# A change to a kernel

A Trainium2 kernel in raw Bass. Each change is traced through the code before it is run; then its result is given, and at the end why.

## The inputs

From the reference program:

~~~python
D_MODEL = 1024
BATCH = 1
SEQ = 256
DEPTH = 2
DEC_BATCH = 8
DEC_SEQ = 1
PAST_LEN = 2048
PAGE_SIZE = 128
MIX_WIDTH = D_MODEL
HG_WIDTH = MIX_WIDTH // 2
HG_HEADS = 4
HG_DK = HG_WIDTH // HG_HEADS
HG_DV = HG_WIDTH // HG_HEADS
HG_CHUNK = 64
LRU_WIDTH = MIX_WIDTH - HG_WIDTH
LRU_BLOCKS = 8
LRU_BW = LRU_WIDTH // LRU_BLOCKS
LRU_C = 8.0
CONV_K = 4
IN_WIDTH = 4 * HG_WIDTH + 2 * LRU_WIDTH
D_FF = 2816
N_EXPERTS = 8
TOP_K = 2
D_FF_EXPERT = 3584
N_DENSE = (DEPTH + 1) // 2
N_MOE = DEPTH // 2
EPS = 1e-6
kernel_name = 'hymba_style_hgrn2_rglru_decoder_step'
_drawn_inputs = setup_inputs
def setup_inputs(seed: int = 0) -> dict:
    key = jax.random.key(seed)
    ks = jax.random.split(key, 32)
    f32 = jnp.float32
    def nrm(k, shape, scale):
        return jax.random.normal(k, shape, f32) * scale
    u = jax.random.uniform(ks[15], (DEPTH, LRU_WIDTH), f32, 0.9, 0.999)
    a0 = u ** (1.0 / LRU_C)
    return {
        'x_prompt': nrm(ks[0], (BATCH, SEQ, D_MODEL), 1.0),
        'x_sample': nrm(ks[1], (DEC_BATCH, DEC_SEQ, D_MODEL), 1.0),
        'state_hgrn': nrm(ks[2], (DEPTH, DEC_BATCH, HG_HEADS, HG_DK, HG_DV), 0.3),
        'state_lru': nrm(ks[3], (DEPTH, DEC_BATCH, LRU_WIDTH), 0.5),
        'state_conv': nrm(ks[4], (DEPTH, DEC_BATCH, CONV_K - 1, LRU_WIDTH), 1.0),
        'norm1_g': 1.0 + nrm(ks[5], (DEPTH, D_MODEL), 0.02),
        'w_in': nrm(ks[6], (DEPTH, D_MODEL, IN_WIDTH), D_MODEL ** -0.5),
        'lower_bounds': nrm(ks[7], (DEPTH, HG_WIDTH), 1.0),
        'hg_norm_g': 1.0 + nrm(ks[8], (DEPTH, HG_WIDTH), 0.02),
        'conv_w': nrm(ks[9], (DEPTH, CONV_K, LRU_WIDTH), CONV_K ** -0.5),
        'conv_b': nrm(ks[10], (DEPTH, LRU_WIDTH), 0.01),
        'w_ra': nrm(ks[11], (DEPTH, LRU_BLOCKS, LRU_BW, LRU_BW), LRU_BW ** -0.5),
        'b_ra': nrm(ks[12], (DEPTH, LRU_WIDTH), 0.01),
        'w_ix': nrm(ks[13], (DEPTH, LRU_BLOCKS, LRU_BW, LRU_BW), LRU_BW ** -0.5),
        'b_ix': nrm(ks[14], (DEPTH, LRU_WIDTH), 0.01),
        'lru_lambda': jnp.log(a0) - jnp.log1p(-a0),
        'w_out': nrm(ks[16], (DEPTH, MIX_WIDTH, D_MODEL), MIX_WIDTH ** -0.5),
        'norm2_g': 1.0 + nrm(ks[17], (DEPTH, D_MODEL), 0.02),
        'ffn_w1': nrm(ks[18], (N_DENSE, D_MODEL, D_FF), D_MODEL ** -0.5),
        'ffn_w3': nrm(ks[19], (N_DENSE, D_MODEL, D_FF), D_MODEL ** -0.5),
        'ffn_w2': nrm(ks[20], (N_DENSE, D_FF, D_MODEL), D_FF ** -0.5),
        'router_w': nrm(ks[21], (N_MOE, D_MODEL, N_EXPERTS), D_MODEL ** -0.5),
        'moe_w1': nrm(ks[22], (N_MOE, N_EXPERTS, D_MODEL, D_FF_EXPERT), D_MODEL ** -0.5),
        'moe_w3': nrm(ks[23], (N_MOE, N_EXPERTS, D_MODEL, D_FF_EXPERT), D_MODEL ** -0.5),
        'moe_w2': nrm(ks[24], (N_MOE, N_EXPERTS, D_FF_EXPERT, D_MODEL), D_FF_EXPERT ** -0.5),
        'final_norm_g': 1.0 + nrm(ks[25], (D_MODEL,), 0.02),
    }
def setup_inputs(seed=0):
    import zlib
    import numpy as np
    out = dict(_drawn_inputs(seed))
    spreads = {}
    factors = {'hg_norm_g': 3.025, 'b_ra': 26.184, 'b_ix': 17.41, 'final_norm_g': 7.863}
    for name, (base, spread) in spreads.items():
        noise = np.random.default_rng([zlib.crc32(name.encode()), seed]).standard_normal(out[name].shape)
        drawn = base * np.exp(spread * noise) if base else spread * noise
        out[name] = __import__('jax').numpy.asarray(drawn.astype(out[name].dtype))
    for name, factor in factors.items():
        out[name] = (out[name] * factor).astype(out[name].dtype)
    return out
~~~

## The kernel

This version passes the check below. Parts that the changes do not touch are left out, as marked.

~~~python
import concourse.bass as bass
from concourse import mybir
from contextlib import ExitStack
F32 = mybir.dt.float32
F32R = mybir.dt.float32r
I32 = mybir.dt.int32
ALU = mybir.AluOpType
ACT = mybir.ActivationFunctionType
AX = mybir.AxisListType
D, P = 1024, 128
DC = D // P
DEPTH = 2
NPROMPT, NSAMPLE = 256, 8
T = NPROMPT + NSAMPLE
HEADS = 4
TAPS = 4
D_FF, D_FFE, EXPERTS = 2816, 3584, 8
EPS = 1e-6
MERGE_ORDER = [4, 5, 6, 7, 0, 1, 2, 3]
SLOTS = P
PRODUCTS = 17
START = 1
GATE_BANK = [2, 3, 5]
TURN_BANK = [2, 3, 5, 6]
STATES_FIRST = 2
NORM_BANK = [4, 4, 0, 4, 4]
TINY, LN_TINY = 1e-19, -43.74911676688687
TOKEN_TILES = [(0, 0, 128), (1, 128, 128), (2, 256, 8)]
RAW, SPLIT = 6, 3
EARLY = [1, 2]
LEVEL_LAG = SPLIT + 4
UNIT = 2048
IN_UNITS, OUT_UNITS = 12, 4
FF_STEPS = D_FF // 256
EX_STEPS = D_FFE // 512
IN_BASE = [0, IN_UNITS + OUT_UNITS + 3 * FF_STEPS]
OUT_BASE = [b + IN_UNITS for b in IN_BASE]
FF_BASE = OUT_BASE[0] + OUT_UNITS
EX_BASE = OUT_BASE[1] + OUT_UNITS
EX_UNITS = 6 * EX_STEPS
IN_COLS = [512, 0, 1024, 2048, 2560, 1536]
V_N1, V_N2, V_NF, V_LB, V_HG, V_CW, V_CB, V_RA, V_IX, V_LAM, V_ROWS = (
    0, 16, 32, 40, 48, 56, 88, 96, 104, 112, 120)
V_SLRU, V_SCONV, V_COLS = 128, 192, 384
O_LRUP, O_CONVP, O_LRUS, O_XRS, O_COLS = 0, 4, 16, 48, 80
def trunk(nc, x_prompt, x_sample, state_hgrn, state_lru, state_conv, norm1_g, w_in, lower_bounds,
# ... lines 47 to 51 left out
    with ctx:
        base0 = (nc.sbuf_base + 31) // 32 * 32
        slab_bytes = (nc.sbuf_usable_end - base0 - 64) // 32 * 32
        ctx.enter_context(nc.sbuf_tensor("slab", [P, slab_bytes // 4], F32))
        places = {}
        def at(name, offset, shape, dt=F32):
            size = 4
            for n in shape:
                size *= n
            assert offset % 32 == 0 and offset + size <= slab_bytes, (name, offset, size)
            places[name] = offset + (size + 31) // 32 * 32
            return nc.alloc_sbuf_tensor_at(name, [P] + list(shape), dt, offset=base0 + offset)
        def end(name):
            return places[name]
# ... lines 66 to 73 left out
        before = at("before", end("iota"), [P])
# ... lines 75 to 79 left out
        HH = end("small")
# ... lines 81 to 83 left out
        WORK = end("h_lo")
        zq = at("zq", WORK, [HEADS, T])
        zf = at("zf", end("zq"), [HEADS, T])
        zv = at("zv", end("zf"), [HEADS, T])
        zg = at("zg", end("zv"), [HEADS, T])
# ... lines 89 to 99 left out
        v_diag = [at("v_diag0", end("v_tok"), [2, HEADS, P], F32R),
                  at("v_diag1", end("key"), [2, HEADS, P], F32R)]
        xc = at("xc", end("k_tok"), [HEADS, T])
        heads = lev[0]
        m_hi = at("m_hi", places["lev0"], [DC, T], F32R)
        m_lo = at("m_lo", places["lev2"], [DC, T], F32R)
        s_fin = at("s_fin", end("xc"), [HEADS, P])
        outs = at("outs", end("s_fin"), [O_COLS])
        outs_t = at("outs_t", end("outs"), [P])
# ... lines 109 to 133 left out
        ps = ctx.enter_context(nc.psum_tensor("ps", [P, 8, 512], F32))
# ... lines 135 to 144 left out
        def sem(name):
            names[name] = ctx.enter_context(nc.semaphore(name))
            return names[name]
# ... lines 148 to 159 left out
        z_done, z_free = sem("z_done"), sem("z_free")
        f_sig, q_sig, g_sig, gelu_in, gelu_sig = (sem("f_sig"), sem("q_sig"), sem("g_sig"),
                                                  sem("gelu_in"), sem("gelu_sig"))
        f_ready, q_ready, cum_ready = sem("f_ready"), sem("q_ready"), sem("cum_ready")
        gelu_ready, vs_high, vs_split = sem("gelu_ready"), sem("vs_high"), sem("vs_split")
        qf_ready, qk_done, st_read = sem("qf_ready"), sem("qk_done"), sem("st_read")
        clamp_ready, ln_ready = sem("clamp_ready"), sem("ln_ready")
        lev_in, lev_exp, lev_ready = sem("lev_in"), sem("lev_exp"), sem("lev_ready")
        sc_done, sc_taken = sem("sc_done"), sem("sc_taken")
        v_turned, v_ready = sem("v_turned"), sem("v_ready")
        kd_in, kd_exp, kd_ready, kd_turned, kd_tok_ready = (
# ... lines 171 to 176 left out
        conv_ready, gates_done, gates_ready = (sem("conv_ready"), sem("gates_done"),
                                               sem("gates_ready"))
# ... lines 179 to 201 left out
        def unit_of(base, i=0):
            return base % RAW, base % SPLIT, 16 * (base // RAW + 1) + 16 * i, base + RAW * i
# ... lines 204 to 206 left out
            def load(base, src, i=0, first=False):
                slot, _, _, u = unit_of(base, i)
                if not first:
                    sp.wait_ge(split, u - RAW + 1)
                shape = list(src.shape)
                dst = raw[:, slot, :].rearrange("p (c n) -> p c n", c=shape[1])
                sp.dma_start(dst, src).then_inc(landed[slot], 16)
# ... lines 214 to 217 left out
            def columns(w, n0, n=256):
                return w.rearrange("(c p) n -> p c n", p=P)[:, :, n0:n0 + n]
            def load_in(l):
                for u in range(IN_UNITS):
                    load(IN_BASE[l] + u, columns(w_in[l], IN_COLS[u // 2] + 256 * (u % 2)),
                         first=IN_BASE[l] + u < RAW)
                for u in range(OUT_UNITS):
                    load(OUT_BASE[l] + u, columns(w_out[l], 256 * u))
# ... lines 226 to 245 left out
            def load_up(base, e, n0, i):
                for k, w in enumerate((ew1, ew3)):
                    for half in range(2):
                        load(base + 2 * k + half,
                             w[:, bass.ds(e * DC + 4 * half, 4), bass.ds(n0, 512)], i)
            def load_down(base, e, s, i):
                for half in range(2):
                    load(base + half,
                         ew2[:, bass.ds(e * (4 * EX_STEPS) + s * 4 + 2 * half, 2), :], i)
            def expert(b, e):
                it = (b * EXPERTS + e) * EX_STEPS
                load_up(EX_BASE, e, 0, it)
                with sp.Fori(1, EX_STEPS) as s:
                    load_up(EX_BASE + 4, e, s * 512, it + s - 1)
                    load_down(EX_BASE + 8, e, s - 1, it + s - 1)
                load_down(EX_BASE + 4 + 6 * (EX_STEPS - 1), e, EX_STEPS - 1, it)
# ... lines 262 to 270 left out
        def _(pool):
            steps = [0]
            def link(ins):
                steps[0] += 1
                ins.then_inc(pool_step, 1)
                pool.wait_ge(pool_step, steps[0])
# ... lines 277 to 280 left out
            pool.memset(eps, EPS).then_inc(pool_step, 1)
            steps[0] = 5
            pool.wait_ge(pool_step, 5)
            link(pool.affine_select(out=ident[:, :], in_=ident[:, :], compare_op=ALU.not_equal,
                                    fill=1.0, base=0, pattern=[[-1, P]], channel_multiplier=1))
            pool.affine_select(out=before[:, :], in_=ones[:, :], compare_op=ALU.is_gt, fill=0.0,
                               base=0, pattern=[[1, P]], channel_multiplier=-1
                               ).then_inc(pool_step, 1)
            pool.affine_select(out=valid, in_=valid, compare_op=ALU.is_gt, fill=0.0, base=T,
                               pattern=[[-P, 3]], channel_multiplier=-1).then_inc(pool_step, 1)
            pool.iota(iota[:, :], pattern=[[1, P]], base=0, channel_multiplier=0,
                      allow_small_or_imprecise_dtypes=True).then_inc(pool_step, 1)
            pool.iota(rank, pattern=[[-1, EXPERTS]], base=EXPERTS, channel_multiplier=0,
                      allow_small_or_imprecise_dtypes=True).then_inc(pool_step, 1)
            pool.iota(xor_st[:, 0, :], pattern=[[0, P]], base=0, channel_multiplier=1
                      ).then_inc(pool_step, 1)
            pool.iota(xor_st[:, 1, :], pattern=[[1, P]], base=0, channel_multiplier=0
                      ).then_inc(pool_step, 1)
            steps[0] += 6
            pool.wait_ge(pool_step, steps[0])
            pool.sem_inc(consts, 1)
            for l in range(DEPTH):
                for k, w in enumerate((w_ra, w_ix)):
                    for half in range(2):
                        rows = slice(64 * half, 64 * half + 64)
                        pool.dma_start(gate_w[rows, l, k, :, rows],
                                       w[l].rearrange("(j two) c d -> two c j d", two=2)[half]
                                       ).then_inc(gw_landed, 16)
            pool.dma_start(rw[:, :, :], router_w[0].rearrange("(c p) e -> p c e", p=P)
                           ).then_inc(rw_landed, 16)
            pool.dma_start(conv_sample[:, :, 0:2, :], state_conv[:, :, 1:3, :]
                           ).then_inc(rows_stored, 16)
            for l in range(DEPTH):
                pool.wait_ge(cum_ready, l + 1)
                for k in range(8):
                    half = 1 << k
                    if k >= 3:
                        pool.wait_ge(sc_done, PRODUCTS * l + (2 * (k - 3) + 4))
                    parts = lambda a: a[:, :, 0:NPROMPT].rearrange(
                        "p h (n two m) -> p h n two m", two=2, m=half)
                    cv, xv = parts(cum), parts(lev[k % 3])
                    mid = cv[:, :, :, 0, half - 1:half].broadcast_to(
                        [P, HEADS, NPROMPT // (2 * half), half])
                    pool.tensor_tensor(xv[:, :, :, 0, :], mid, cv[:, :, :, 0, :], ALU.subtract
                                       ).then_inc(lev_in, 1)
                    pool.tensor_tensor(xv[:, :, :, 1, :], cv[:, :, :, 1, :], mid, ALU.subtract
                                       ).then_inc(lev_in, 1)
                pool.wait_ge(sc_done, PRODUCTS * l + 14)
                pool.tensor_tensor(lev[2][:, :, 0:NPROMPT],
                                   cum[:, :, NPROMPT - 1:NPROMPT].broadcast_to(
                                       [P, HEADS, NPROMPT]), cum[:, :, 0:NPROMPT], ALU.subtract
                                   ).then_inc(kd_in, 1)
                pool.wait_ge(z_free, 4 + 24 * l + 20)
                link(pool.tensor_tensor(zf[:, :, :], zr[:, :, :], zr[:, :, :], ALU.mult))
                link(pool.tensor_scalar(zf[:, :, :], zf[:, :, :], 0.044715, 1.0, ALU.mult,
                                        ALU.add))
                pool.tensor_tensor(zf[:, :, :], zf[:, :, :], zr[:, :, :], ALU.mult
                                   ).then_inc(gelu_in, 1)
                pool.wait_ge(gelu_sig, l + 1)
                pool.tensor_tensor(zr[:, :, :], zr[:, :, :], zf[:, :, :], ALU.mult
                                   ).then_inc(gelu_ready, 1)
                pool.wait_ge(st_landed, 16 * (l + 1))
                for b in range(NSAMPLE):
                    pool.wait_ge(st_read, NSAMPLE * l + b + 1)
                    f_b = forget[:, :, NPROMPT + b:NPROMPT + b + 1].broadcast_to([P, HEADS, P])
                    st = hstate[:, HEADS * b:HEADS * (b + 1), :]
                    pool.tensor_tensor(st, st, f_b, ALU.mult).then_inc(st_decayed, 1)
# ... lines 348 to 379 left out
        def _(act):
            steps = [0]
            def link(ins):
                steps[0] += 1
                ins.then_inc(act_step, 1)
                act.wait_ge(act_step, steps[0])
            def hi(base, i=0):
                r, s, lands, u = unit_of(base, i)
                act.wait_ge(landed[r], lands)
                if not isinstance(u, int) or u >= SPLIT:
                    act.wait_ge(used, u - SPLIT + 1)
                act.activation(w_hi[:, s, :], raw[:, r, :], ACT.Copy).then_inc(hi_made, 1)
# ... lines 392 to 406 left out
            def norm(n, chunk_sum, unit=None):
                for c in range(DC):
                    act.wait_ge(x_sum, chunk_sum(c))
                    act.activation(sq[:, c, :], xT[:, c, :], ACT.Square).then_inc(sq_ready, 1)
                if unit is not None:
                    hi(unit)
                act.wait_ge(ssq_done, n + 1)
                act.activation(rstd[:, 0, :], ps[:, NORM_BANK[n], 0:T], ACT.Sqrt, bias=eps,
                               scale=1.0 / D).then_inc(root_done, 1)
            def norm_hi(n):
                if n in (1, 3):
                    act.wait_ge(st_stored, 16 * ((n + 1) // 2))
                for c in range(DC):
                    act.wait_ge(h_full, DC * n + c + 1)
                    act.activation(h_hi[:, c, :], hF[:, c, :], ACT.Copy).then_inc(h_hi_made, 1)
            def z_out(l, n):
# ... lines 423 to 432 left out
                else:
                    dst = (zf, zq, zv, None, zr, zg)[group]
                    act.activation(dst[:, h, :], bank[:, 0:T], ACT.Copy).then_inc(z_free, 1)
            def mixer(l):
                ib, ob = IN_BASE[l], OUT_BASE[l]
                for u in range(IN_UNITS + SPLIT):
# ... lines 439 to 460 left out
                    if u == SPLIT + 3:
                        zs(8)
                        act.activation(xc[:, :, :], zq[:, :, :], ACT.Sigmoid).then_inc(q_sig, 1)
                        act.wait_ge(clamp_ready, l + 1)
                        act.activation(lev[0][:, :, :], lev[0][:, :, :], ACT.Ln
# ... lines 466 to 485 left out
                def gate(n):
                    act.wait_ge(gates_done, 8 * l + n + 1)
                    j = n % 4
                    bias = vecT[:, (V_RA, V_IX)[n // 4] + 4 * l + j:][:, 0:1]
                    act.activation(lev[1 + n // 4][:, j, :], ps[:, GATE_BANK[n % 3], 0:T],
                                   ACT.Sigmoid, bias=bias).then_inc(gates_ready, 1)
# ... lines 492 to 516 left out
                def merge_high(n):
                    c = MERGE_ORDER[n]
                    act.wait_ge(merged, DC * l + n + 1)
                    src = heads[:, c, :] if c < HEADS else xc[:, c - HEADS, :]
                    act.activation(m_hi[:, c, :], src, ACT.Copy).then_inc(m_hi_made, 1)
                act.wait_ge(o_ready, l + 1)
# ... lines 523 to 538 left out
            def ff_act(s, used_w1):
                act.wait_ge(used, used_w1)
                act.wait_ge(ff_g_done, s)
                act.activation(ff_silu[:, :, :], ps[:, 0:2, 0:T], ACT.Silu
                               ).then_inc(ff_silu_done, 1)
            def ff_high(s, parity):
                act.wait_ge(ff_g_done, s + 1)
                act.activation(ff_hi[:, parity, :, :], ff_g[:, :, :], ACT.Copy
                               ).then_inc(ff_hi_done, 1)
# ... lines 548 to 577 left out
            def gather_high(it):
                for half in range(2):
                    act.wait_ge(gathered, it * 4 + (half + 1))
                    act.activation(xg[:, 0, 4 * half:4 * half + 4, :],
                                   ps[:, 5 + half, :].rearrange("p (c n) -> p c n", c=4),
                                   ACT.Copy).then_inc(xg_hi, 1)
            def y_high(it):
                act.wait_ge(y_gated, it * 2 + 2)
                act.wait_ge(spread, START + it * DC)
                act.activation(y_ex[:, 0, :], y_f[:, :], ACT.Copy).then_inc(y_hi, 1)
# ... lines 588 to 598 left out
                    def silu(s, w1_used):
                        act.wait_ge(used, w1_used)
                        act.wait_ge(g_done, START + s)
                        act.activation(ex_silu[:, :], ps[:, 0, :], ACT.Silu
                                       ).then_inc(silu_done, 1)
                    def turned_high(s):
                        act.wait_ge(g_turned, START + s + 1)
                        act.activation(gT[:, 0, :, :].rearrange("p j n -> p (j n)"), ps[:, 2, :],
                                       ACT.Copy).then_inc(gT_hi, 1)
# ... lines 608 to 628 left out
        def _(dve):
            steps = [0]
            def link(ins):
                steps[0] += 1
                ins.then_inc(dve_step, 1)
                dve.wait_ge(dve_step, steps[0])
            def lo(base, i=0):
                r, s, _, u = unit_of(base, i)
                dve.wait_ge(hi_made, u + 1)
                dve.tensor_tensor(w_lo[:, s, :], raw[:, r, :], w_hi[:, s, :].bitcast(F32),
                                  ALU.subtract).then_inc(split, 1)
            def bc(ap, n):
                return ap.broadcast_to([P, HEADS, n])
# ... lines 642 to 693 left out
            def setup_masks():
                dve.wait_ge(consts, 1)
                link(dve.tensor_tensor(xor_st[:, 2, :], xor_st[:, 0, :], xor_st[:, 1, :],
                                       ALU.bitwise_xor))
                link(dve.tensor_tensor(xor_f[:, 0, :], xor_st[:, 2, :], before[:, :], ALU.mult))
                for k in range(7):
                    link(dve.tensor_scalar(xor_f[:, 1, :], xor_f[:, 0, :], float(1 << k), None,
                                           ALU.is_ge))
                    link(dve.scalar_tensor_tensor(out=masks[:, k, :], in0=xor_f[:, 0, :],
                                                  scalar=float(2 << k), in1=xor_f[:, 1, :],
                                                  op0=ALU.is_lt, op1=ALU.mult))
            def mixer(l):
                ib, ob = IN_BASE[l], OUT_BASE[l]
                v = lambda col: vecT[:, col:col + 1]
                dve.wait_ge(x_sum, 8 if l == 0 else 16 + 8 * FF_STEPS)
                link(dve.memset(zx[:, :, 0:3], 0.0))
                def forget_and_key():
                    dve.wait_ge(f_sig, 2 * l + 2)
                    for h in range(HEADS):
                        k = 4 * l + h
                        link(dve.tensor_scalar(key[:, h, :], lev[1][:, h, :], omlb[:, k:k + 1],
                                               None, ALU.mult))
                        link(dve.tensor_scalar(forget[:, h, :], lev[0][:, h, :],
                                               omlb[:, k:k + 1], lbv[:, k:k + 1],
                                               ALU.mult, ALU.add))
                    dve.sem_inc(f_ready, 1)
                    dve.tensor_scalar(lev[0][:, :, :], forget[:, :, :], TINY, None, ALU.max
                                      ).then_inc(clamp_ready, 1)
                    link(dve.tensor_scalar(lev[1][:, :, :], forget[:, :, :], TINY, None,
                                           ALU.is_lt))
                    link(dve.scalar_tensor_tensor(out=lev[1][:, :, :], in0=zf[:, :, :],
                                                  scalar=-LN_TINY, in1=lev[1][:, :, :],
                                                  op0=ALU.add, op1=ALU.mult))
                def log_forget():
                    dve.wait_ge(q_sig, l + 1)
                    dve.tensor_tensor(zq[:, :, :], zq[:, :, :], xc[:, :, :], ALU.mult
                                      ).then_inc(q_ready, 1)
                    dve.wait_ge(ln_ready, l + 1)
                    link(dve.tensor_tensor(lev[0][:, :, :], lev[0][:, :, :], lev[1][:, :, :],
                                           ALU.add))
                    link(dve.memset(lev[1][:, 0, 0:NPROMPT], 1.0))
                    for h in range(HEADS):
                        link(dve.tensor_tensor_scan(cum[:, h, 0:NPROMPT],
                                                    lev[1][:, 0, 0:NPROMPT],
                                                    lev[0][:, h, 0:NPROMPT], 0.0, ALU.mult,
                                                    ALU.add))
                    dve.sem_inc(cum_ready, 1)
                def level_finish(k):
                    half, x = 1 << k, lev[k % 3]
                    parts = lambda a: a[:, :, 0:NPROMPT].rearrange(
                        "p h (n two m) -> p h n two m", two=2, m=half)
                    xv, qv, kv = parts(x), parts(zq), parts(key)
                    dve.wait_ge(lev_exp, 8 * l + k + 1)
                    dve.tensor_tensor(xv[:, :, :, 0, :], xv[:, :, :, 0, :], kv[:, :, :, 0, :],
                                      ALU.mult).then_inc(lev_ready, 1)
                    dve.tensor_tensor(xv[:, :, :, 1, :], xv[:, :, :, 1, :], qv[:, :, :, 1, :],
                                      ALU.mult).then_inc(lev_ready, 1)
                def take(n, c, k):
                    dve.wait_ge(sc_done, PRODUCTS * l + n + 1)
                    bank = ps[:, 4 + n % 4, :].rearrange("p (h t) -> p h t", h=HEADS)
                    if k is None:
                        ins = dve.tensor_tensor(sc[:, c, :, :], bank, bc(ident[:, None, :], P),
                                                ALU.mult)
                    elif k == 7:
                        ins = dve.tensor_copy(sc[:, c, :, :], bank)
                    else:
                        ins = dve.copy_predicated(sc[:, c, :, :], bc(masks[:, k:k + 1, :], P),
                                                  bank)
                    ins.then_inc(sc_taken, 1)
                def conv(j):
                    if j == 0:
                        dve.wait_ge(z_free, 4 + 24 * l + 16)
                    link(dve.tensor_scalar(xc[:, j, 0:NPROMPT], zx[:, j, 0:NPROMPT],
                                           v(V_CW + 16 * l + j), v(V_CB + 4 * l + j),
                                           ALU.mult, ALU.add))
                    for tap in range(1, TAPS):
                        link(dve.scalar_tensor_tensor(
                            out=xc[:, j, 0:NPROMPT], in0=zx[:, j, tap:tap + NPROMPT],
                            scalar=v(V_CW + 16 * l + 4 * tap + j), in1=xc[:, j, 0:NPROMPT],
                            op0=ALU.mult, op1=ALU.add))
                xs = outs[:, O_XRS:O_XRS + 32].rearrange("p (b j) -> p j b", j=HEADS)
                qk = tmp[:, 32:64].rearrange("p (j b) -> p j b", j=4)
                own = tmp[:, 64:96].rearrange("p (j b) -> p j b", j=4)
                xcs, part = xc[:, :, NPROMPT:T], tmp[:, 0:32].rearrange("p (j b) -> p j b", j=4)
                def conv_samples():
                    old = vecT[:, V_SCONV + 96 * l:V_SCONV + 96 * l + 96].rearrange(
                        "p (b t j) -> p t j b", t=3, j=HEADS)
                    for tap in range(TAPS):
                        w = bc(vecT[:, V_CW + 16 * l + 4 * tap:V_CW + 16 * l + 4 * tap + 4, None],
                               8)
                        src = old[:, tap] if tap < 3 else xs
                        link(dve.tensor_tensor(part if tap else xcs, src, w, ALU.mult))
                        if tap:
                            link(dve.tensor_tensor(xcs, xcs, part, ALU.add))
                    link(dve.tensor_tensor(xcs, xcs,
                                           bc(vecT[:, V_CB + 4 * l:V_CB + 4 * l + 4, None], 8),
                                           ALU.add))
                    cp = outs[:, O_CONVP:O_CONVP + 12].rearrange("p (t j) -> p j t", j=HEADS)
                    link(dve.tensor_copy(cp, zx[:, :, NPROMPT:NPROMPT + 3]))
                    dve.sem_inc(conv_ready, 1)
                def sample_queries():
                    dve.wait_ge(q_ready, l + 1)
                    qs, ks = zq[:, :, NPROMPT:T], key[:, :, NPROMPT:T]
                    link(dve.tensor_tensor(qk, qs, ks, ALU.mult))
                    dve.tensor_tensor(qs, qs, forget[:, :, NPROMPT:T], ALU.mult
                                      ).then_inc(qf_ready, 1)
                for u in range(IN_UNITS + SPLIT):
                    if u >= EARLY[l]:
                        lo(ib + u)
                    if l == 0 and u == SPLIT - 1:
                        setup()
                    if l == 0 and u == SPLIT:
                        setup_masks()
                    if l == 0 and u == SPLIT + 2:
                        setup_rates()
                    if u == SPLIT + 1:
                        forget_and_key()
                    if u == SPLIT + 3:
                        log_forget()
                    if u >= LEVEL_LAG:
                        k = u - LEVEL_LAG
                        level_finish(k)
                        if k == 1:
                            take(0, 0, None)
                            take(1, 1, None)
                            dve.wait_ge(sc_taken, PRODUCTS * l + 2)
                        if k >= 1:
                            take(2 * k, 0, k - 1)
                            take(2 * k + 1, 1, k - 1)
                            dve.wait_ge(sc_taken, PRODUCTS * l + 2 * k + 2)
                    if u == 9:
                        sample_queries()
                    if 10 <= u < 14:
                        conv(u - 10)
                    if u == 13:
                        conv_samples()
                x = lev[2][:, :, 0:NPROMPT]
                dve.wait_ge(vs_high, l + 1)
                dve.tensor_tensor(vs[:, 1, :, :], zv[:, :, NPROMPT:T], vs[:, 0, :, :].bitcast(F32),
                                  ALU.subtract).then_inc(vs_split, 1)
                dve.wait_ge(kd_exp, l + 1)
                dve.tensor_tensor(x, x, key[:, :, 0:NPROMPT], ALU.mult).then_inc(kd_ready, 1)
                take(16, 2, 7)
                dve.wait_ge(g_sig, l + 1)
                link(dve.tensor_tensor(zg[:, :, :], zg[:, :, :], cum[:, :, :], ALU.mult))
                dve.wait_ge(gates_ready, 8 * (l + 1))
                link(dve.tensor_tensor(lev[2][:, :, :], lev[2][:, :, :], xc[:, :, :], ALU.mult))
                dve.wait_ge(decay_ready, 8 * (l + 1))
                link(dve.tensor_tensor(cum[:, :, :], lev[1][:, :, :], lev[1][:, :, :], ALU.mult))
                dve.scalar_tensor_tensor(out=zx[:, :, :], in0=cum[:, :, :], scalar=1.0,
                                         in1=zx[:, :, :], op0=ALU.add, op1=ALU.mult
                                         ).then_inc(om_ready, 1)
                def new_state(b):
                    dve.wait_ge(kv_done, NSAMPLE * l + b + 1)
                    dve.wait_ge(st_decayed, NSAMPLE * l + b + 1)
                    for h in range(HEADS):
                        st = hstate[:, HEADS * b + h, :]
                        dve.scalar_tensor_tensor(
                            out=st, in0=ps[:, 5 + b % 3, P * h:P * h + P],
                            scalar=key[:, h, NPROMPT + b:NPROMPT + b + 1], in1=st,
                            op0=ALU.mult, op1=ALU.add).then_inc(st_new, 1)
                dve.wait_ge(om_root, l + 1)
                link(dve.tensor_tensor(lev[2][:, :, :], lev[2][:, :, :], zx[:, :, :], ALU.mult))
                for j in range(HEADS):
                    link(dve.tensor_tensor_scan(xc[:, j, 0:NPROMPT], lev[1][:, j, 0:NPROMPT],
                                                lev[2][:, j, 0:NPROMPT], 0.0, ALU.mult, ALU.add))
                dve.wait_ge(qk_done, l + 1)
                link(dve.tensor_tensor(own, ps[:, 5, 0:HEADS * NSAMPLE].rearrange(
                    "p (j b) -> p j b", j=4), zv[:, :, NPROMPT:T], ALU.mult))
                dve.wait_ge(o_done, l + 1)
                link(dve.tensor_copy(heads[:, :, :], ps[:, 0:4, 0:T]))
                dve.tensor_tensor(heads[:, :, NPROMPT:T], heads[:, :, NPROMPT:T], own, ALU.add
                                  ).then_inc(o_ready, 1)
                h0 = vecT[:, V_SLRU + 32 * l:V_SLRU + 32 * l + 32].rearrange("p (b j) -> p j b",
                                                                            j=HEADS)
                link(dve.tensor_tensor(xcs, h0, lev[1][:, :, NPROMPT:T], ALU.mult))
# ... lines 870 to 872 left out
                dve.tensor_copy(outs[:, O_LRUP:O_LRUP + 4, None],
                                xc[:, :, NPROMPT - 1:NPROMPT]).then_inc(rows_in, 1)
                dve.wait_ge(rows_in, l + 1)
                dve.wait_ge(gelu_ready, l + 1)
                link(dve.tensor_tensor(xc[:, :, :], xc[:, :, :], zr[:, :, :], ALU.mult))
                dve.sem_inc(merged, HEADS)
                def merge_low(n):
                    c = MERGE_ORDER[n]
                    dve.wait_ge(m_hi_made, DC * l + n + 1)
                    src = heads[:, c, :] if c < HEADS else xc[:, c - HEADS, :]
                    dve.tensor_tensor(m_lo[:, c, :], src, m_hi[:, c, :].bitcast(F32),
                                      ALU.subtract).then_inc(m_split, 1)
# ... lines 885 to 913 left out
            def ff_gate(s, parity, w3_used):
                dve.wait_ge(used, w3_used)
                dve.wait_ge(ff_silu_done, s + 1)
                dve.wait_ge(ff_split, s)
                dve.tensor_tensor(ff_g[:, :, :], ff_silu[:, :, :], ps[:, 2:4, 0:T], ALU.mult
                                  ).then_inc(ff_g_done, 1)
                dve.wait_ge(ff_hi_done, s + 1)
                dve.tensor_tensor(ff_lo[:, parity, :, :], ff_g[:, :, :],
                                  ff_hi[:, parity, :, :].bitcast(F32), ALU.subtract
                                  ).then_inc(ff_split, 1)
            def ff_add(tiles, chunks=range(DC)):
                for c in chunks:
                    dve.wait_ge(y_done, tiles + (DC + c + 1))
                    dve.wait_ge(x_sum, tiles + (16 + c - 7))
                    dve.tensor_tensor(xT[:, c, :], xT[:, c, :], ps[:, 4 + c % 4, 0:T], ALU.add
                                      ).then_inc(x_sum, 1)
            def ff_step(i, k, add, first=False):
                b = FF_BASE + 2 + 3 * k
                s = i * 2 + (k + 1)
                lo(b, i)
                ff_gate(s - 1, k, i * RAW + (b if first else b - 1))
                if add:
                    ff_add((s - 2) * DC)
                lo(b + 1, i)
                lo(b + 2, i)
# ... lines 939 to 966 left out
            def turned_tokens_low(n):
                t, half = n // 2, n % 2
                rows = TOKEN_TILES[t][2]
                cols = slice(512 * half, 512 * half + 512)
                dve.wait_ge(ht_hi, n + 1)
                dve.tensor_tensor(h_tok[0:rows, 1, t, cols], ps[0:rows, TURN_BANK[n % 4], :],
                                  h_tok[0:rows, 0, t, cols].bitcast(F32), ALU.subtract
                                  ).then_inc(ht_split, 1)
            def first_best(src, sel, best):
                link(dve.tensor_reduce(best[:, :, 0:1], src, AX.X, ALU.max))
                link(dve.tensor_tensor(E1, src, b3(best), ALU.is_equal))
                link(dve.tensor_tensor(W, E1, rank3, ALU.mult))
                link(dve.tensor_reduce(E1[:, :, 0:1], W, AX.X, ALU.max))
                link(dve.tensor_tensor(sel, W, b3(E1), ALU.is_equal))
# ... lines 981 to 1021 left out
            def make_pick(it, column):
                dve.wait_ge(pickT_done, START + it)
                for t in range(3):
                    dve.tensor_scalar(pick[:, t, :], iota[:, :],
                                      place[:, t, bass.ds(column, 1)], None, ALU.is_equal
                                      ).then_inc(pick_ready, 1)
            def gather_low(it):
                for half in range(2):
                    dve.wait_ge(gathered, it * 4 + (3 + half))
                    dve.tensor_copy(xg[:, 1, 4 * half:4 * half + 4, :],
                                    ps[:, 5 + half, :].rearrange("p (c n) -> p c n", c=4)
                                    ).then_inc(xg_lo, 1)
            def y_gate(it):
                dve.wait_ge(used, it * EX_UNITS + EX_BASE)
                dve.wait_ge(pickT_ready, START + it * 2)
                dve.wait_ge(y_split, START + it)
                for half in range(2):
                    dve.tensor_scalar(y_f[:, 512 * half:512 * half + 512], ps[:, 3 + half, :],
                                      gslot, None, ALU.mult).then_inc(y_gated, 1)
            def y_low(it):
                dve.wait_ge(y_hi, it + 1)
                dve.tensor_tensor(y_ex[:, 1, :], y_f[:, :], y_ex[:, 0, :].bitcast(F32),
                                  ALU.subtract).then_inc(y_split, 1)
            def add(it, c):
                dve.wait_ge(spread, START + it * DC + (c + 1))
                dve.wait_ge(added, START + it * DC + c)
                dve.tensor_tensor(xT[:, c, :], xT[:, c, :], ps[:, 5 + c % 2, 0:T],
                                  ALU.add).then_inc(added, 1)
# ... lines 1050 to 1062 left out
                    def gate(s, w3_used):
                        dve.wait_ge(used, w3_used)
                        dve.wait_ge(silu_done, s + 1)
                        dve.wait_ge(g_turned, START + s)
                        dve.tensor_tensor(ex_g[:, :], ex_silu[:, :], ps[:, 1, :], ALU.mult
                                          ).then_inc(g_done, 1)
                    def turned_low(s):
                        dve.wait_ge(gT_hi, s + 1)
                        dve.tensor_tensor(gT[:, 1, :, :].rearrange("p j n -> p (j n)"),
                                          ps[:, 2, :],
                                          gT[:, 0, :, :].rearrange("p j n -> p (j n)").bitcast(
                                              F32), ALU.subtract).then_inc(gT_split, 1)
# ... lines 1075 to 1117 left out
        def _(pe):
            def mm3(out, l_hi, l_lo, r_hi, r_lo, start, stop):
                pe.matmul(out, l_hi, r_hi, start=start, stop=False)
                pe.matmul(out, l_hi, r_lo, start=False, stop=False)
                return pe.matmul(out, l_lo, r_hi, start=False, stop=stop)
# ... lines 1123 to 1131 left out
            def norm(n):
                for c in range(DC):
                    pe.wait_ge(sq_ready, DC * n + c + 1)
                    ins = pe.matmul(ps[:, NORM_BANK[n], 0:T], ones[:, :], sq[:, c, :], start=(c == 0),
                                    stop=(c == DC - 1))
                ins.then_inc(ssq_done, 1)
            def project(base, j, bank, x_hi=h_hi, x_lo=h_lo, order=range(DC), parts=None):
                _, s, _, _ = unit_of(base)
                wh = w_hi[:, s, :].rearrange("p (c n) -> p c n", c=DC)
                wl = w_lo[:, s, :].rearrange("p (c n) -> p c n", c=DC)
                cols = slice(P * j, P * j + P)
                for n, c in enumerate(order):
                    if parts:
                        pe.wait_ge(parts[0], parts[1] + n + 1)
                    ins = mm3(ps[:, bank, 0:T], wh[:, c, cols], wl[:, c, cols], x_hi[:, c, :],
                              x_lo[:, c, :], n == 0, n == DC - 1)
                return ins
            def mixer(l, norm_n):
                ib, ob = IN_BASE[l], OUT_BASE[l]
                n = 0
                def scores(left, right, c, across=False):
                    nonlocal n
                    if n >= 4:
                        pe.wait_ge(sc_taken, PRODUCTS * l + n - 3)
                    for h in range(HEADS):
                        rc = 1 if across else c
                        ins = pe.matmul(ps[:, 4 + n % 4, P * h:P * h + P],
                                        left[:, h, P * c:P * c + P],
                                        right[:, h, P * rc:P * rc + P], start=True, stop=True)
                    ins.then_inc(sc_done, 1)
                    n += 1
                def level(k):
                    pe.wait_ge(lev_ready, 16 * l + 2 * k + 2)
                    scores(lev[k % 3], lev[k % 3], 0, across=(k == 7))
                    if k < 7:
                        scores(lev[k % 3], lev[k % 3], 1)
                for u in range(IN_UNITS):
                    pe.wait_ge(split, ib + u + 1)
                    for j in range(2):
                        t = 2 * u + j
                        pe.wait_ge(z_free, 24 * l + t + 1)
                        project(ib + u, j, t % 4,
                                parts=(h_split, DC * norm_n) if t == 0 else None
                                ).then_inc(z_done, 1)
                    pe.wait_ge(z_done, 24 * l + t + 1)
                    pe.sem_inc(used, 1)
                    if u == 5:
                        pe.wait_ge(q_ready, l + 1)
                        scores(key, zq, 0)
                        scores(key, zq, 1)
                    if u >= 5:
                        level(u - 5)
                pe.wait_ge(z_free, 4 + 24 * l + 24)
                for c in range(2):
                    for h in range(HEADS):
                        ins = pe.transpose(ps[:, c, P * h:P * h + P],
                                           zv[:, h, P * c:P * c + P], ident[:, :])
                ins.then_inc(v_turned, 1)
                level(7)
                pe.wait_ge(conv_ready, l + 1)
                pe.wait_ge(gw_landed, 16 * 8)
                for n8 in range(8):
                    j = n8 % 4
                    if n8 >= 3:
                        pe.wait_ge(gates_ready, 8 * l + n8 - 2)
                    pe.matmul(ps[:, GATE_BANK[n8 % 3], 0:T], gate_w[:, l, n8 // 4, j, :],
                              xc[:, j, :], start=True, stop=True).then_inc(gates_done, 1)
                    if n8 == 2:
                        pe.wait_ge(kd_ready, l + 1)
                        pe.wait_ge(sc_taken, PRODUCTS * l + 16)
                        for c in range(2):
                            for h in range(HEADS):
                                ins = pe.transpose(ps[:, 6 + c, P * h:P * h + P],
                                                   lev[2][:, h, P * c:P * c + P], ident[:, :])
                        ins.then_inc(kd_turned, 1)
                pe.wait_ge(v_ready, l + 1)
                pe.wait_ge(kd_tok_ready, l + 1)
                pe.wait_ge(sc_taken, PRODUCTS * (l + 1))
                for h in range(HEADS):
                    for c in range(2):
                        ins = pe.matmul(ps[:, 4, P * h:P * h + P], k_tok[:, c, h, :],
                                        v_tok[:, c, h, :], start=(c == 0), stop=(c == 1))
                ins.then_inc(fin_done, 1)
                pe.wait_ge(gates_ready, 8 * (l + 1))
                for h in range(HEADS):
                    pe.matmul(ps[:, h, 0:P], v_tok[:, 0, h, :], sc[:, 0, h, :], start=True,
                              stop=True)
                    pe.matmul(ps[:, h, P:2 * P], v_tok[:, 0, h, :], sc[:, 2, h, :], start=True,
                              stop=False)
                    pe.matmul(ps[:, h, P:2 * P], v_tok[:, 1, h, :], sc[:, 1, h, :], start=False,
                              stop=True)
                pe.wait_ge(qf_ready, l + 1)
                pe.matmul(ps[:, 5, 0:HEADS * NSAMPLE], ones[:, :], tmp[:, 32:64], start=True,
                          stop=True).then_inc(qk_done, 1)
                pe.wait_ge(st_landed, 16 * (l + 1))
                for b in range(NSAMPLE):
                    for h in range(HEADS):
                        col = NPROMPT + b
                        ins = pe.matmul(ps[:, h, col:col + 1], hstate[:, HEADS * b + h, :],
                                        zq[:, h, col:col + 1], start=True, stop=True)
                    ins.then_inc(st_read, 1)
                pe.wait_ge(st_read, NSAMPLE * (l + 1))
                pe.sem_inc(o_done, 1)
                def spread_value(b):
                    pe.wait_ge(diag_ready, 2 * (NSAMPLE * l + b + 1))
                    if b < 3:
                        pe.wait_ge(o_root, l + 1)
                    else:
                        pe.wait_ge(st_new, HEADS * (NSAMPLE * l + b - 2))
                    for part in range(2):
                        ins = pe.matmul(ps[:, 5 + b % 3, :], ones_r[:, :],
                                        v_diag[b % 2][:, part, :, :].rearrange("p h v -> p (h v)"),
                                        start=(part == 0), stop=(part == 1))
                    ins.then_inc(kv_done, 1)
# ... lines 1246 to 1280 left out
            def up(base, i, bank):
                pe.wait_ge(split, i * RAW + (base + 1))
                for j in range(2):
                    ins = project(base, j, bank + j)
                ins.then_inc(used, 1)
# ... lines 1286 to 1322 left out
            def turn_tokens(n):
                t, half = n // 2, n % 2
                _, t0, rows = TOKEN_TILES[t]
                if n >= 4:
                    pe.wait_ge(ht_split, n - 3)
                for c in range(4):
                    ins = pe.transpose(ps[0:rows, TURN_BANK[n % 4], P * c:P * c + P],
                                       hF[:, 4 * half + c, t0:t0 + rows], ident[:, :])
                ins.then_inc(ht_turned, 1)
# ... lines 1332 to 1347 left out
            def gather(it, part):
                pe.wait_ge(pick_ready, it * 3 + 3)
                for half in range(2):
                    if part:
                        pe.wait_ge(xg_hi, it * 2 + (half + 1))
                    for c in range(4):
                        for t in range(3):
                            ins = pe.matmul(ps[:, 5 + half, P * c:P * c + P],
                                            h_tok[:, part, t, (4 * half + c) * P:
                                                  (4 * half + c + 1) * P],
                                            pick[:, t, :], start=(t == 0), stop=(t == 2))
                    ins.then_inc(gathered, 1)
            def scatter(it, c):
                if c == 0:
                    pe.wait_ge(pickT_ready, START + it * 2)
                    pe.wait_ge(y_split, START + it + 1)
                    pe.wait_ge(xg_lo, it * 2 + 2)
                if c >= 2:
                    pe.wait_ge(added, START + it * DC + (c - 1))
                pe.matmul(ps[:, 5 + c % 2, 0:T], y_ex[:, 0, c * P:(c + 1) * P],
                          pickT[:, :], start=True, stop=False)
                pe.matmul(ps[:, 5 + c % 2, 0:T], y_ex[:, 1, c * P:(c + 1) * P],
                          pickT[:, :], start=False, stop=True).then_inc(spread, 1)
# ... lines 1371 to 1377 left out
                    def up_half(base, i, bank, half):
                        _, sl, _, _ = unit_of(base)
                        wh = w_hi[:, sl, :].rearrange("p (c n) -> p c n", c=4)
                        wl = w_lo[:, sl, :].rearrange("p (c n) -> p c n", c=4)
                        pe.wait_ge(split, i * RAW + (base + 1))
                        for c in range(4):
                            k = 4 * half + c
                            ins = mm3(ps[:, bank, :], xg[:, 0, k, :], xg[:, 1, k, :],
                                      wh[:, c, :], wl[:, c, :], k == 0, k == DC - 1)
                        ins.then_inc(used, 1)
                    def turn(s):
                        pe.wait_ge(g_done, START + s + 1)
                        pe.wait_ge(gT_split, START + s)
                        for j in range(4):
                            ins = pe.transpose(ps[:, 2, P * j:P * j + P],
                                               ex_g[:, P * j:P * j + P], ident[:, :])
                        ins.then_inc(g_turned, 1)
# ... lines 1395 to 1474 left out
_INS = ['x_prompt', 'x_sample', 'state_hgrn', 'state_lru', 'state_conv', 'norm1_g', 'w_in',
# ... lines 1476 to 1478 left out
_OUTS = [(1, 256, 1024), (8, 1, 1024), (2, 1, 4, 128, 128), (2, 1, 512), (2, 1, 3, 512),
         (2, 8, 4, 128, 128), (2, 8, 512), (2, 8, 3, 512)]
def kernel(**inputs):
# ... lines 1482 to 1487 left out
    for name in _INS:
        a = _np.ascontiguousarray(inputs[name])
        arrays[f"in_{name}_dram"] = a
        args.append(nc.dram_tensor(f"in_{name}_dram", a.shape, _mybir.dt.from_np(a.dtype),
                                   kind="ExternalInput").ap())
    for i, shape in enumerate(_OUTS):
        args.append(nc.dram_tensor(f"out_{i}_dram", shape, _mybir.dt.float32,
# ... lines 1495 to 1499 left out
~~~

## The check

Each version is built for the chip and then run in the instruction-level simulator with its race detector on. The run must end, and the outputs must be finite and agree with the reference within bounds. A version can fail by a data race, a semaphore race, a deadlock, NaN or inf, wrong values, a read of memory that it has not written, or a refusal by the build. The simulator fills memory that was never written with NaN and refuses most reads of bytes that still belong to an earlier tile. The race detector takes semaphore waits and drains, with what follows from them, as order. Queue order serves between TensorE's matmuls and transposes, except in the row-tile case below; on another engine it does not order a compute instruction's write after an earlier compute instruction's read, whatever the distance. It also counts as data races, when nothing orders them, two engines on one PSUM bank and 32-partition quadrant, reads included; two matmuls from different row tiles of one tiling mode into one bank and quadrant; and two Pool instructions in which different Q7 cores both read or both write the same 16 partitions, the cores being counted from each operand's start partition. A wait on an engine's compute instruction covers its earlier compute instructions. Most reads of SBUF or PSUM bytes last written under another tensor's name are refused, padding included.

## Change 1, to the kernel above

~~~diff
--- before.py
+++ after.py
@@ -791,6 +791,10 @@
                     cp = outs[:, O_CONVP:O_CONVP + 12].rearrange("p (t j) -> p j t", j=HEADS)
                     link(dve.tensor_copy(cp, zx[:, :, NPROMPT:NPROMPT + 3]))
                     dve.sem_inc(conv_ready, 1)
+                def take_level(k):
+                    take(2 * k + 2, 0, k)
+                    take(2 * k + 3, 1, k)
+                    dve.wait_ge(sc_taken, PRODUCTS * l + 2 * k + 4)
                 def sample_queries():
                     dve.wait_ge(q_ready, l + 1)
                     qs, ks = zq[:, :, NPROMPT:T], key[:, :, NPROMPT:T]
@@ -817,10 +821,8 @@
                             take(0, 0, None)
                             take(1, 1, None)
                             dve.wait_ge(sc_taken, PRODUCTS * l + 2)
-                        if k >= 1:
-                            take(2 * k, 0, k - 1)
-                            take(2 * k + 1, 1, k - 1)
-                            dve.wait_ge(sc_taken, PRODUCTS * l + 2 * k + 2)
+                        if k >= 2:
+                            take_level(k - 2)
                     if u == 9:
                         sample_queries()
                     if 10 <= u < 14:
@@ -833,6 +835,7 @@
                                   ALU.subtract).then_inc(vs_split, 1)
                 dve.wait_ge(kd_exp, l + 1)
                 dve.tensor_tensor(x, x, key[:, :, 0:NPROMPT], ALU.mult).then_inc(kd_ready, 1)
+                take_level(6)
                 take(16, 2, 7)
                 dve.wait_ge(g_sig, l + 1)
                 link(dve.tensor_tensor(zg[:, :, :], zg[:, :, :], cum[:, :, :], ALU.mult))
@@ -1179,14 +1182,15 @@
                         pe.wait_ge(q_ready, l + 1)
                         scores(key, zq, 0)
                         scores(key, zq, 1)
-                    if u >= 5:
-                        level(u - 5)
+                    if u >= 6:
+                        level(u - 6)
                 pe.wait_ge(z_free, 4 + 24 * l + 24)
                 for c in range(2):
                     for h in range(HEADS):
                         ins = pe.transpose(ps[:, c, P * h:P * h + P],
                                            zv[:, h, P * c:P * c + P], ident[:, :])
                 ins.then_inc(v_turned, 1)
+                level(6)
                 level(7)
                 pe.wait_ge(conv_ready, l + 1)
                 pe.wait_ge(gw_landed, 16 * 8)
~~~

### Trace

1. The hunks, in order.
 - DVE mixer, new `take_level(k)`: takes n = 2k+2 and 2k+3 (banks `4 + n % 4`) into `sc[:, 0]` and `sc[:, 1]`, then waits `sc_taken` at 17l + 2k + 4.
 - DVE loop: `if k >= 1: take(2 * k, ...)` becomes `if k >= 2: take_level(k - 2)`.
 - DVE after the loop: `take_level(6)` stands after the `kd_ready` product and before `take(16, 2, 7)`.
 - PE loop: `level(u - 5)` from u = 5 becomes `level(u - 6)` from u = 6.
 - PE after the loop: `level(6)` is added between the `v_turned` transposes and `level(7)`.

2. Numbering of products. PE still issues n = 0, 1 at u = 5 through `scores(key, zq, 0)` and `scores(key, zq, 1)`. Level k then gives n = 2k+2 and 2k+3 for k = 0..6, and level 7 gives n = 16. On DVE, `take_level(0)` takes 2, 3 with mask 0. `take_level(3)` takes 8, 9 with mask 3, and `take_level(6)` takes 14, 15 with mask 6. The loop runs k = 0..7, so it calls `take_level` 0..5, and the seventh call follows it. All 17 products are taken once, with the same masks and in the same order. Values on a quiet schedule are therefore unchanged.

3. Do successive writes into `sc` stay ordered? The removed wait was 17l + 2k + 2 after takes 2k and 2k+1. The new one is 17l + 2j + 4 after takes 2j+2 and 2j+3, which also covers both takes. At k = 1 the wait at 2 still follows takes 0 and 1. Two takes within a pair write different `c`. Each later predicated copy into a slot follows a completed one.

4. Can the later schedule form a cycle? First trip: PE u = 6 runs level 0, which needs `lev_ready` 2 from DVE u = 7. There `lo(ib + 7)` needs `hi`, whose `used` wait reaches only to unit 4. Nothing there waits for level 0. DVE k = 2 then waits `sc_done` for n = 2, 3, issued at PE u = 6, before PE needs anything from `take_level(0)`.
 Middle: level 2 at PE u = 8 has n = 6, 7 and waits `sc_taken` 3, 4. These come from `take_level(0)` at DVE k = 2, the same trip that supplies `lev_ready` for level 2.
 Late: level 5 at PE u = 11 has n = 12, 13 and waits `sc_taken` 9, 10, given by `take_level(3)` at k = 5.
 Level 6 waits 11, 12, given by `take_level(4)` at k = 6. Level 7 waits 13, given by the first take of `take_level(5)` at k = 7. That call waits `sc_done` 13, 14, which level 5 supplied. No cycle shows in these lines.

5. Pool's part of the chain. For k >= 3 it waits `sc_done` at 2(k-3)+4, which is level k-3 complete, so `lev[k % 3]` is free. For k = 7 that is 12, level 4, issued at PE u = 10. Level 4's own waits are 7 and 8, met at DVE k = 4 by `take_level(2)`. The `kd_in` instruction waits 14, which is level 5, the last user of `lev[2]`. All are reachable before DVE stops at `kd_exp`. Act's full loop is left out in part; its position between `lev_in` and `lev_exp` is not fully visible, and no cycle can be shown from the printed lines.

6. Does the late `take_level(6)` block? PE must reach level 6 without anything that DVE issues after `kd_ready`. It needs `z_free` (Act), `lev_ready` 14 and `sc_taken` 12, all earlier on DVE. Then `take_level(6)` proceeds, and the PE wait `sc_taken` 17l + 16 at `n8 == 2` is met by it. Level 6 reads `lev[0]`. The printed later write of that storage is the copy to `heads`, behind `o_done`, which PE raises much later.

7. Who else writes the score banks 4..7 after these delayed takes? Product n = 13 uses bank 4 + 13 % 4 = 5; n = 14 uses 6, n = 15 uses 7 and n = 16 uses 4. The kd transposes write banks 6 and 7 behind `sc_taken` 16, which covers takes 14 and 15. The `fin_done` matmuls write bank 4 behind `sc_taken` 17. Bank 5 remains: `GATE_BANK = [2, 3, 5]`, so gate n8 = 2 writes `ps[:, 5, 0:T]`.

8. What orders take 13, which reads bank 5, before gate n8 = 2? The take is the second of `take_level(5)`, issued at DVE k = 7 (u = 14) after both `lev_ready` increments of `level_finish(7)`. Apart from earlier, weaker ones, those of the loop and of level 6, the PE waits ahead of that gate are:
 - level 7's `lev_ready` 16l + 16, met by `level_finish(7)`, which precedes the take;
 - level 7's `pe.wait_ge(sc_taken, PRODUCTS * l + n - 3)` with n = 16, that is 13, which counts takes 0..12 only;
 - `conv_ready`, raised at u = 13 in `conv_samples()`, one trip before k = 7;
 - `gw_landed`, from DMA, and the `z_free` wait before the transposes, from Act's evacuations.
 The gate has `gates_ready` waits only for n8 >= 3. The wait `sc_taken` 16 stands inside `if n8 == 2:` after the gate matmul has been issued. None of these covers take 13.

9. Could the older order have come from a line now moved? Before the change, takes 12 and 13 stood at k = 6, followed by a DVE wait on their `sc_taken` count, and `level_finish(7)` came after. Its `lev_ready` increment thus carried take 13 to PE. After the change take 13 stands behind `level_finish(7)`, and that path is gone.

10. Is the overlap a real conflict? Take 13 is a `copy_predicated` reading all 512 columns of bank 5 on 128 partitions. Gate n8 = 2 is a TensorE matmul with `start=True` writing columns 0..263 on 128 partitions. The Trainium skill, in its PSUM page, says two engines on the same bank and quadrant at once raise a collision and must be guarded by semaphore. Here the bytes overlap as well. With take 12 finished and take 13 just begun, PE may pass 13, run level 7 and gates 0 and 1, then write bank 5. A late take could even read gate data, but the missing order alone is enough for the detector.

11. Weighing. The sums, masks, buffer reuse and the remaining bank guards close, and no deadlock appears in the printed lines. The unordered pair in bank 5, take 13 against gate n8 = 2, arises first in layer 0 and again in layer 1. The detector works from waits, so luck in timing does not hide it. The forecast is a data race on a PSUM bank.

Verdict before the run: it fails with a data race (chance of passing: 4 in 100).

### Result

The version failed with a data race.

~~~text
PsumBankConflict: PSUM bank conflict (core 0): PE WRITE(ps) and the earlier DVE READ(ps) both use PSUM bank 5, partitions 0-31, and nothing orders them: the earlier instruction is DVE instruction #172 and engine PE is only synchronized with DVE instructions through #171.
Prior Instruction I-1868 : DVE CopyPredicated wait:S[sc_done]>=14 out=[dt.float32@sc_77_set+512:[[1536, 128], [1, 512]]] in=[dt.int32@masks_57_set+640:[[896, 128], [0, 4], [1, 128]], dt.float32@ps_set+2560:[[4096, 128], [1, 512]]]  update:S[sc_taken]++1
Current Instruction I-3926 :  PE Matmult out=[dt.float32@ps_set+2560:[[4096, 128], [1, 264]]] in=[dt.float32@xc_82_set+528:[[1056, 128], [1, 264]], dt.float32@gate_w_59_set+256:[[2048, 128], [1, 128]]] start_tensor_calc=True stop_tensor_calc=True tile_size=(128, 128) tile_position=(0, 0)  update:S[gates_done]++1
~~~

## Trying a fix

Steps 7 to 10 found this fault. DVE instruction #172, waiting `sc_done` >= 14, is take 13 reading bank 5; the PE Matmult updating `gates_done` is gate n8 = 2. PE knows DVE only through #171, take 12. A wait for `sc_taken` at 17l + 14 must precede that gate.

~~~diff
--- before.py
+++ after.py
@@ -1199,4 +1199,6 @@
                     if n8 >= 3:
                         pe.wait_ge(gates_ready, 8 * l + n8 - 2)
+                    if n8 == 2:
+                        pe.wait_ge(sc_taken, PRODUCTS * l + 14)
                     pe.matmul(ps[:, GATE_BANK[n8 % 3], 0:T], gate_w[:, l, n8 // 4, j, :],
                               xc[:, j, :], start=True, stop=True).then_inc(gates_done, 1)
~~~

Count 14 covers takes 0 to 13, so bank 5 is read out before gate 2 writes it. Take 13 needs only `sc_done` 14 from level 5, already issued, so the wait adds no cycle. Banks 6, 7 and 4 keep their guards at 16 and 17. The remaining risk is a left-out reuse that relied on level 6 preceding `v_turned`; the printed users of `lev[0]` show none, so passing is likely. Chance of passing: 88 in 100.

The patched version passed the check.

The patched version passed, so `sc_taken` 14 before gate `n8 == 2` supplies the missing order without a deadlock in the simulator; it was not run on a chip. The patch cures the fault and keeps the later levels and takes. It gives up only an overlap of that gate with take 13; gates 0 and 1 need not wait for it. Gate 5, also in bank 5, follows in PE order, so the printed lines show no other place to mend.

## Why change 1 failed

The deciding rule, in the check's text and the Trainium skill's PSUM page alike, is that two engines on one bank and quadrant need an order. In the passing kernel take 13 ran at k = 6, before `level_finish(7)`, whose `lev_ready` count of 16 carried it to PE. A chip could be harmed too: the page gives `PSUM_COLLISION` and wrong reads on overlap, and the gate also overwrites columns 0 to 263 that the take reads. Whether they overlap in time is not run.

The trace in hindsight. The forecast of a data race was right, and steps 7 to 9 decided it. Step 5 left Act's position open because part of its loop is not printed; the patched version keeps the delayed levels and takes and finishes, so the simulator met no deadlock there. Step 10's late take reading gate data stays not run.

To carry over. When a PSUM evacuation is moved past the instruction whose semaphore another engine waits on, list every later access by another engine to that bank and quadrant and check that a wait, direct or through a chain of waits, still orders it after the moved read, since an order carried by an unrelated semaphore can be lost with the move.
